# A change to a kernel

A Trainium2 kernel in Tile. Each change is traced through the code before it is run; then its result is given, and at the end why.

## The inputs

From the reference program:

~~~python
D_MODEL = 1024
BATCH = 1
SEQ = 512
DEPTH = 1
PLE_DIM = 256
EPS = 1e-6
SSD_HEADDIM = 64
SSD_INNER = D_MODEL
SSD_HEADS = SSD_INNER // SSD_HEADDIM
SSD_GROUPS = 2
SSD_STATE = 128
SSD_CONV = 4
SSD_CHUNK = 128
SSD_CONV_CH = SSD_INNER + 2 * SSD_GROUPS * SSD_STATE
CONF_CH = D_MODEL
CONF_KERNEL = 31
OFF_XBC = SSD_INNER
OFF_DT = OFF_XBC + SSD_CONV_CH
OFF_GLU = OFF_DT + SSD_HEADS
OFF_GATE = OFF_GLU + 2 * CONF_CH
N_IN = OFF_GATE + 2 * D_MODEL
N_GROUPS = 4
EXPERTS_PER_GROUP = 8
N_EXPERTS = N_GROUPS * EXPERTS_PER_GROUP
TOP_K = 2
D_EXPERT = 512
MOE_BLOCK = 256
kernel_name = 'hybrid_ssd_conformer_hmoe_block'
~~~

The reference program's inputs, by name, type and shape:

~~~text
x: float32 [1, 512, 1024]
p: float32 [1, 1, 512, 256]
norm_mix_g: float32 [1, 1024]
w_in: float32 [1, 1024, 6672]
ssd_conv_w: float32 [1, 4, 1536]
ssd_conv_b: float32 [1, 1536]
ssd_dt_bias: float32 [1, 16]
ssd_a_log: float32 [1, 16]
ssd_d: float32 [1, 16]
ssd_norm_g: float32 [1, 1024]
w_ssd_out: float32 [1, 1024, 1024]
conf_dw_w: float32 [1, 31, 1024]
conf_dw_b: float32 [1, 1024]
conf_ln_g: float32 [1, 1024]
conf_ln_b: float32 [1, 1024]
w_conf_out: float32 [1, 1024, 1024]
w_o: float32 [1, 1024, 1024]
norm_ffn_g: float32 [1, 1024]
router_group_w: float32 [1, 1024, 4]
router_group_b: float32 [1, 4]
router_expert_w: float32 [1, 1024, 32]
router_expert_b: float32 [1, 32]
expert_w_gate: float32 [1, 32, 1024, 512]
expert_w_up: float32 [1, 32, 1024, 512]
expert_w_down: float32 [1, 32, 512, 1024]
norm_ple_g: float32 [1, 1024]
w_ple_gate: float32 [1, 1024, 1024]
w_ple_proj: float32 [1, 256, 1024]
final_norm_g: float32 [1024]
~~~

## The kernel

This version passes the check below. Parts that the changes do not touch are left out, as marked.

~~~python
# ... lines 1 to 4 stand in the diff
from concourse import mybir
from concourse._compat import with_exitstack
F32 = mybir.dt.float32
F32R = mybir.dt.float32r
BF = mybir.dt.bfloat16
I32 = mybir.dt.int32
AF = mybir.ActivationFunctionType
OP = mybir.AluOpType
AX = mybir.AxisListType
D = 1024
T = 512
NT = T // 128
KD = D // 128
EPS = 1e-6
# ... lines 19 to 25 left out
OFF_GATE = OFF_GLU + 2 * D
# ... lines 27 to 33 left out
CK = 31
_CH = {}
_o = 0
for _n, _w in (("mix", 8), ("c4w", 48), ("c4b", 12), ("ssdg", 8), ("dww", 8 * CK), ("dwb", 8),
# ... lines 38 to 42 left out
PLAN = ["1111", "11ss1", "2ss1", "11ss1", "2ss1", "11ss1", "11ss1"]
GROUPS = []
CAP = []
for _g in PLAN:
    _q = []
    for _i, _t in enumerate(_g):
        _b = len(CAP)
        if _t == "s":
            if _q[-1][-1][3] == SL // 2 and _q[-1][-1][2] == 0:
                _q[-1].append((_b, 0, SL // 2, SL // 2))
            else:
                _q.append([(_b, 0, 0, SL // 2)])
            CAP.append(SL // 2)
        else:
            _q.extend([(_b, SL * _m, 0, SL)] for _m in range(int(_t)))
            CAP.append(SL * int(_t))
    GROUPS.append(_q)
assert len(CAP) == NEXP and all(len(_q) == EG for _q in GROUPS)
RANK = [0] * NEXP
# ... lines 62 to 68 stand in the diff
    _CST[_n] = (_o, _w)
    _o += _w
NCST = _o
class Parts:
    def __init__(self, tiles, n):
        self.tiles = tiles
        self.n = n
    def __getitem__(self, i):
        t = self.tiles[i[1] // self.n]
        return t[i[0], i[2]] if self.n == 1 else t[i[0], i[1] % self.n, i[2]]
class Timed:
    def __init__(self, eng, clock, cost):
        self.eng = eng
        self.clock = clock
        self.cost = cost
    def __getattr__(self, name):
        f = getattr(self.eng, name)
        def call(*a, **k):
            o = k["out"] if "out" in k else a[0] if a else None
            if o is not None and hasattr(o, "shape"):
# ... lines 89 to 91 left out
                self.clock[0] += self.cost(n, a)
# ... lines 93 to 104 left out
def tile_hybrid(ctx: ExitStack, tc: tile.TileContext, x, p, chan, rowv, rows, cst, w_in, w_ssd, w_conf, w_o,
# ... lines 106 to 110 left out
    def st(shape, dt, tag, bufs=1):
        return sb.tile(shape, dt, name=tag, tag=tag, bufs=bufs)
    def acc():
        return ps.tile([128, 512], F32, name="acc", tag="acc", bufs=6)
    def acc2():
        return ps.tile([128, 512], F32, name="acc2", tag="acc2", bufs=2)
    def mm(o, a, b, start, stop):
        nc.tensor.matmul(o, a, b, start=start, stop=stop)
        if b.dtype == F32:
            nc.pe[0] += max(0.1, 3 * o.shape[-1] / 2370)
# ... lines 121 to 125 left out
    nc.vector.tensor_scalar(ch("dww", 0, KD * CK), ch("dww", 0, KD * CK), 0.5, None, op0=OP.mult)
    rwv = st([128, rowv.shape[1]], F32, "rowv")
    nc.gpsimd.dma_start(rwv, rowv.to_broadcast([128, rowv.shape[1]]))
    ident = st([128, 128], F32, "ident")
    nc.gpsimd.memset(ident, 0.0)
    nc.gpsimd.affine_select(out=ident, in_=ident, compare_op=OP.not_equal, fill=1.0, base=0,
                            pattern=[[-1, 128]], channel_multiplier=1)
    tri = st([128, 128], F32, "tri")
    nc.gpsimd.memset(tri, 1.0)
    nc.gpsimd.affine_select(out=tri, in_=tri, compare_op=OP.is_ge, fill=0.0, base=0,
# ... lines 136 to 143 stand in the diff
    nc.gpsimd.memset(negm, 0.0)
    nc.gpsimd.affine_select(out=negm, in_=negm, compare_op=OP.is_ge, fill=-1e30, base=0,
                            pattern=[[1, 128]], channel_multiplier=-1)
    negr = st([128, 128], F32R, "negr")
    nc.vector.tensor_copy(negr, negm)
    def junk():
        return st([128, D], BF, "k2", 4)
    def rstd_of(ss, n, w):
        x = st([128, w], F32, "rsx", 2)
        nc.vector.tensor_scalar(x, ss, 1.0 / n, EPS, op0=OP.mult, op1=OP.add)
        i = st([128, w], I32, "rsi")
        nc.vector.tensor_scalar(i, x.bitcast(I32), 1, None, op0=OP.logical_shift_right)
        nc.vector.tensor_scalar(i, i, -1.0, 1597463007.0, op0=OP.mult, op1=OP.add)
        nc.vector.tensor_scalar(x, x, -0.5, None, op0=OP.mult)
        r = st([128, w], F32, "rst", 2)
        y = i.bitcast(F32)
        t = st([128, w], F32, "rsx", 2)
        for _ in range(3):
            nc.vector.tensor_mul(t, y, y)
            nc.vector.tensor_mul(t, t, x)
            nc.vector.scalar_tensor_tensor(r, t, 1.5, y, op0=OP.add, op1=OP.mult)
            y = r
        return r
    def split_t(dsth, dstl, src, g):
        if g is not None:
            nc.scalar.activation(dsth, src, AF.Copy, scale=g)
            nc.vector.scalar_tensor_tensor(dstl, src, g, dsth, op0=OP.mult, op1=OP.subtract)
        else:
            nc.scalar.copy(dsth, src)
            nc.vector.tensor_sub(dstl, src, dsth)
# ... lines 174 to 181 stand in the diff
    state = {"n": 0, "load": 0, "split": 0, "lo": 0, "credit": 0, "top": 0}
    room = {"raw": 4, "H": 0}
    def load(src, pool="raw"):
        loads.append(dict(src=src, pool=pool, users=0))
        return loads[-1]
    def unit(ld, mms, cut=None, cost=0.0):
        if ld is not None:
            if not isinstance(ld, dict):
                ld = load(ld)
            ld["users"] += 1
        units.append(dict(ld=ld, mms=mms, cut=cut, cost=cost))
        return len(units) - 1
    def job(n, f, *a):
        jobs[n].append((f, a))
    tasks = []
    PACE = 1.46
    def task(early, late, cost, f, *a):
        tasks.append((early, late, cost, f, a))
    def pump():
        while state["load"] < len(loads):
            ld = loads[state["load"]]
            if room[ld["pool"]] <= 0:
                return
            room[ld["pool"]] -= 1
            src = ld["src"]()
            t = st([128] + list(src.shape[1:]), F32, ld["pool"], 4 if ld["pool"] == "raw" else 6)
            nc.sync.dma_start(t, src)
            ld["t"] = t
            state["load"] += 1
# ... lines 211 to 215 left out
    def split_hi():
        n = state["split"]
        if n >= len(units):
            return
        state["split"] += 1
        u = units[n]
        ld = u["ld"]
        if ld is None:
            return
        if "t" not in ld:
            pump()
        u["raw"] = ld["t"] if u["cut"] is None else u["cut"](ld["t"])
        u["wh"], u["wl"] = pair_of(n, list(u["raw"].shape))
        nc.scalar.copy(u["wh"], u["raw"])
    def split_lo():
        n = state["lo"]
        if n >= len(units):
            return
        state["lo"] += 1
        u = units[n]
        ld = u["ld"]
        if ld is None:
            return
        nc.vector.tensor_sub(u["wl"], u["raw"], u["wh"])
        ld["users"] -= 1
        if ld["users"] == 0:
            room[ld["pool"]] += 1
# ... lines 243 to 254 stand in the diff
            t = min((t for t in tasks if t[0] <= n), key=lambda t: t[1], default=None)
            if t is None or (state["credit"] <= 0 and t[1] > n):
                break
            tasks.remove(t)
            state["credit"] -= t[2]
            t[3](*t[4])
    def step():
        n = state["n"]
        top = state["top"]
        if n < NB:
            while state["split"] <= min(n + 2, top):
                split()
        else:
            while state["split"] <= min(n + 4, top):
                split_hi()
            while state["lo"] <= min(n + 3, top):
                split_lo()
        pump()
        u = units[n]
        if u["mms"] is not None:
            u["mms"](u["wh"], u["wl"])
        after(u["cost"])
    def idle():
        after(0.0)
    def run(upto=None):
        while state["n"] < (len(units) if upto is None else upto):
            step()
    def block(w, r0, nr, c0, ncol):
        return lambda: w[r0:r0 + nr, c0:c0 + ncol].rearrange("(k p) n -> p k n", p=128)
    P = {}
    def proj(key, w, c0, ah, alo):
        def mms(wh, wl):
# ... lines 287 to 292 stand in the diff
        return unit(block(w, 0, D, c0, 128), mms)
    def tokproj(key, w, ah, alo, n, done=None):
        first = None
        for kb in range(4):
            def mms(wh, wl, kb=kb):
                if kb == 0:
                    P[key, n] = [acc() for _ in range(NT)]
                for c in range(NT):
                    cs = slice(c * 128, (c + 1) * 128)
                    for kk in range(2):
                        k = 2 * kb + kk
                        o = P[key, n][c]
                        mm(o, ah[al, k, cs], wh[:, kk, :], k == 0, False)
                        mm(o, ah[al, k, cs], wl[:, kk, :], False, False)
                        mm(o, alo[al, k, cs], wh[:, kk, :], False, k == KD - 1)
# ... lines 308 to 312 left out
    xl = Parts(halves(F32, (128, 2, D)), 2)
    xn = Parts(halves(F32, (128, 2, D)), 2)
# ... lines 315 to 318 left out
    r0 = rstd_of(ss, D, NT)
    for c in range(NT):
        nc.vector.tensor_scalar(xn[al, c, al], xl[al, c, al], r0[:, c:c + 1], None, op0=OP.mult)
    uh = st([128, KD, T], F32R, "uh")
    ul = st([128, KD, T], F32R, "ul")
    def u_tile(k):
        pt = acc()
        for c in range(NT):
            nc.tensor.transpose(pt[:, c * 128:(c + 1) * 128], xn[al, c, slice(k * 128, (k + 1) * 128)], ident)
        split_t(uh[:, k, :], ul[:, k, :], pt, ch("mix", k))
    cj = [None] * KD
    queues = []
    def fill(n):
        for i in range(n):
# ... lines 333 to 335 left out
            q.pop(0)()
            if not q:
                queues.remove(q)
    def balance():
        nc.dve[0] = max(nc.dve[0], nc.pe[0] - LAG)
        i = 0
        while queues and nc.dve[0] < nc.pe[0] + LEAD:
            q = queues[1 if i % 3 == 1 and len(queues) > 1 else 0]
            q.pop(0)()
# ... lines 345 to 347 left out
    ln = {}
    def late():
        if "late" not in ln:
            t = st([128, 4, T], F32, "H", 6)
            ln["late"] = [t[:, i, :] for i in range(4)]
        return ln["late"]
# ... lines 354 to 358 left out
    def glu(j):
        nb = proj(("b", j), w_in, OFF_GLU + D + 128 * j, uh, ul)
        na = proj(("a", j), w_in, OFF_GLU + 128 * j, uh, ul)
        loc = {}
        def sig():
            g = st([128, CK - 1 + T], F32, "glu", 3)
            nc.gpsimd.memset(g[:, :CK - 1], 0.0)
            nc.scalar.activation(g[:, CK - 1:], P.pop(("b", j)), AF.Tanh, scale=0.5)
            loc["g"] = g
        def mul():
            g = loc["g"]
            nc.vector.scalar_tensor_tensor(g[:, CK - 1:], g[:, CK - 1:], 1.0, P.pop(("a", j)), op0=OP.add, op1=OP.mult)
            def first():
                c = st([128, T], F32, "cj", 9) if j < 6 else late()[j - 6]
                nc.scalar.activation(c, g[:, CK - 1:], AF.Identity, bias=ch("dwb", j),
                                     scale=ch("dww", CK * j + CK - 1))
                cj[j] = c
            def tap(i):
                c = cj[j]
                nc.vector.scalar_tensor_tensor(c, g[:, i:i + T], ch("dww", CK * j + i), c, op0=OP.mult, op1=OP.add)
                if i == CK - 2:
                    live[0] -= 1
                    if "sum" not in ln:
                        ln["sum"] = st([128, T], F32, "cj", 9)
                        nc.vector.tensor_copy(ln["sum"], c)
                    else:
                        nc.vector.tensor_add(ln["sum"], ln["sum"], c)
            n = state["n"] if j < 6 else max(state["n"], XD)
            job(n + 1, first)
            job(n + 2, queues.append, [lambda i=i: tap(i) for i in range(CK - 1)])
        job(nb + 1, room_glu)
        job(nb + 1, sig)
        job(na + 1, mul)
        return nb
# ... lines 393 to 396 left out
    def xbc(j):
        n = proj(("x", j), w_in, OFF_XBC + 128 * j, uh, ul)
        loc = {}
        def head():
            a = st([128, T], F32, "k2", 4)
            nc.scalar.activation(a, P["x", j], AF.Identity, bias=ch("c4b", j), scale=ch("c4w", 4 * j + 3))
            loc["a"] = a
        def conv():
            pt = P.pop(("x", j))
            a = loc["a"]
            for i in range(3):
                s = 3 - i
                nc.vector.scalar_tensor_tensor(a[:, s:], pt[:, :T - s], ch("c4w", 4 * j + i), a[:, s:],
                                               op0=OP.mult, op1=OP.add)
                fill(1)
        def silu():
            a = loc["a"]
            loc["d"] = a if j < 8 else bt[:, j - 8, :] if j < 10 else ct[:, j - 10, :]
            nc.scalar.activation(loc["d"], a, AF.Silu)
        def trans():
            if not xs:
                xs.extend(halves(F32))
            tp = acc()
            for c in range(NT):
                nc.tensor.transpose(tp[:, c * 128:(c + 1) * 128], loc["d"][:, c * 128:(c + 1) * 128], ident)
            loc["t"] = tp
        def out_():
            o = xs[j // 4][:, :, (j % 4) * 128:(j % 4 + 1) * 128] if j < 8 else btok[:, :, j - 8, :]
            nc.scalar.copy(o, loc["t"].rearrange("p (c n) -> p c n", n=128))
        job(n + 1, head)
        job(n + 1, conv)
        job(n + 2, silu)
        if j < 10:
            job(n + 3, trans)
            job(n + 3, out_)
        return n
    z = st([128, NT, D], F32, "Z")
    def z_quarter(i):
        pt = [None, None]
        def mms(kb, wh, wl):
# ... lines 437 to 442 stand in the diff
                    k = 4 * kb + kk
                    mm(o, uh[al, k, cs], wh[:, kk, :], k == 0 and c % 2 == 0, False)
                    mm(o, uh[al, k, cs], wl[:, kk, :], False, False)
                    mm(o, ul[al, k, cs], wh[:, kk, :], False, k == KD - 1 and c % 2 == 1)
        def epi(b):
            nc.scalar.activation(z[:, 2 * b:2 * b + 2, i * 256:(i + 1) * 256],
                                 pt[b].rearrange("p (c n) -> p c n", n=256), AF.Silu)
        for kb in range(2):
            n = unit(block(w_in, kb * 512, 512, i * 256, 256), lambda wh, wl, kb=kb: mms(kb, wh, wl))
        for b in range(2):
            job(n + 1, epi, b)
    dtw = st([128, KD, 16], F32, "k2", 4)
    nc.gpsimd.dma_start(dtw, w_in[:, OFF_DT:OFF_DT + 16].rearrange("(k p) n -> p k n", p=128))
    dtp = st([128, KD, 2, 16], F32R, "m", 2)
    nc.scalar.copy(dtp[:, :, 0, :], dtw)
    nc.vector.tensor_sub(dtp[:, :, 1, :], dtw, dtp[:, :, 0, :])
    S = {}
    W = [128, NT, 16]
    def sm(n, b=1):
        return st(W, F32, n, b)
    def dt0():
        pt = acc()
        for k in range(KD):
            w = dtp[:, k].rearrange("p a n -> p (a n)")
            mm(pt[:32], w, uh[:, k, :], k == 0, False)
            mm(pt[:32], w, ul[:, k, :], False, k == KD - 1)
        dh = st([32, T], F32, "hm")
        nc.scalar.copy(dh, pt[:32])
        sel2 = st([32, 16], F32, "sel2")
        nc.vector.tensor_add(sel2, ident[:32, :16], ident[:32, 16:32])
        S.update(dh=dh, sel2=sel2)
    def dt1():
        p2 = acc()
        for c in range(NT):
            mm(p2[:, c * 16:(c + 1) * 16], S["dh"][:, c * 128:(c + 1) * 128], S["sel2"], True, True)
        raw = sm("et")
        nc.vector.tensor_add(raw, p2[:, :64].rearrange("p (c n) -> p c n", n=16), rwv[:, None, 0:16].to_broadcast(W))
        e = sm("dtx", 4)
        nc.scalar.activation(e, raw, AF.Abs)
        nc.scalar.activation(e, e, AF.Exp, scale=-1.0)
        ea = st([128, 16], F32, "ea")
        nc.scalar.activation(ea, rwv[:, 16:32], AF.Exp)
        S.update(raw=raw, e=e, ea=ea)
    def dt2():
        raw, e = S["raw"], S["e"]
        q = sm("dtx", 4)
        nc.vector.tensor_scalar(q, e, 2.0, None, op0=OP.add)
        nc.vector.reciprocal(q, q)
        s = sm("dtx", 4)
        nc.vector.tensor_mul(s, e, q)
        s2 = sm("dtx", 4)
        nc.vector.tensor_mul(s2, s, s)
        a = sm("nac")
        nc.vector.tensor_scalar(a, s2, 1.0 / 17, 1.0 / 15, op0=OP.mult, op1=OP.add)
        for m in (13, 11, 9, 7, 5, 3, 1):
            nc.vector.tensor_mul(a, a, s2)
            nc.vector.tensor_scalar(a, a, 1.0 / m, None, op0=OP.add)
        nc.vector.tensor_mul(a, a, s)
        nc.vector.tensor_scalar(raw, raw, 0.0, None, op0=OP.max)
        dt = sm("dt")
        nc.vector.scalar_tensor_tensor(dt, a, 2.0, raw, op0=OP.mult, op1=OP.add)
        dta = sm("dtA")
        nc.vector.scalar_tensor_tensor(dta, dt, -1.0, S["ea"][:, None, :].to_broadcast(W), op0=OP.mult, op1=OP.mult)
        hm = st([48, T], F32R, "hm")
        zt = st([48, T], F32, "prev0")
        nc.vector.memset(zt, 0.0)
        nc.vector.tensor_copy(hm, zt)
        sl = st([48, 16], F32R, "selm")
        nc.vector.tensor_add(sl, ident[:48, :16], ident[:48, 32:48])
        S.update(dt=dt, dta=dta, hm=hm, sl=sl)
    def dt3():
        dta = S["dta"]
        fl = dta.rearrange("p c n -> p (c n)")
        pc = acc()
        mm(pc[:, :64], tri, fl, True, True)
        mm(pc[:, 64:128], ones, fl, True, True)
        ph = acc()
        for c in range(NT):
            mm(ph[:16, c * 128:(c + 1) * 128], dta[:, c, :], tri, True, True)
        S.update(pc=pc, ph=ph)
    def dt4():
        dt, dta, hm, pc, ph = S["dt"], S["dta"], S["hm"], S["pc"], S["ph"]
# ... lines 525 to 530 stand in the diff
        wd = sm("wd")
        nc.vector.tensor_add(wd, tot, nac)
        nc.scalar.activation(wd, wd, AF.Exp)
# ... lines 534 to 539 stand in the diff
    yhl = {}
    prev = [None, None]
    def r3(v):
        return v.rearrange("p (h q) -> p h q", q=HD)
    B8 = [128, 8, HD]
    C = [dict() for _ in range(NT)]
    def ssd_cb(c):
        cs = slice(c * 128, (c + 1) * 128)
# ... lines 548 to 550 left out
        cb = st([128, 2, 128], F32, "cb", 2)
        nc.scalar.copy(cb, pcb[:, :256].rearrange("p (g n) -> p g n", n=128))
        C[c]["cb"] = cb
    def ssd_decay(c, q):
        cs = slice(c * 128, (c + 1) * 128)
        pg = acc()
        mm(pg, identr, negr[:, None, :].to_broadcast([128, 4, 128]), True, False)
        for i in range(4):
            hh = 4 * q + i
            mm(pg[:, i * 128:(i + 1) * 128], S["sl"][:, hh:hh + 1].to_broadcast([48, 128]), S["hm"][:, cs],
               False, i == 3)
        m = st([128, 4, 128], F32, "m", 2)
        for i in range(4):
            hh = 4 * q + i
            nc.scalar.activation(m[:, i, :], pg[:, i * 128:(i + 1) * 128], AF.Exp, bias=S["nac"][:, c, hh:hh + 1])
# ... lines 566 to 575 stand in the diff
        for i in range(4):
            hh = 4 * q + i
            mm(C[c]["py", q // 2][:, (hh % 8) * 64:(hh % 8 + 1) * 64], C[c]["m", q][:, i, :],
               xs[hh // 8][:, c, (hh % 8) * 64:(hh % 8 + 1) * 64], True, True)
    def ssd_skip(c):
        y = st([128, D], F32, "k4", 2)
        for g in range(2):
            gs = slice(g * 512, (g + 1) * 512)
            nc.vector.tensor_tensor(r3(y[:, gs]), r3(xs[g][:, c, :]),
                                    rwv[:, 32 + 8 * g:40 + 8 * g, None].to_broadcast(B8), op=OP.mult)
        C[c]["y"] = y
    def ssd_sum(c, g):
        gs = slice(g * 512, (g + 1) * 512)
        nc.vector.tensor_add(C[c]["y"][:, gs], C[c]["y"][:, gs], C[c].pop(("py", g)))
    def ssd_off(c, g):
# ... lines 591 to 594 left out
        for i in range(8):
            nc.scalar.activation(t[:, i * HD:(i + 1) * HD], po[:, i * HD:(i + 1) * HD], AF.Copy,
                                 scale=S["et"][:, c, 8 * g + i:8 * g + i + 1])
        C[c]["off", g] = t
    def ssd_add(c, g):
        gs = slice(g * 512, (g + 1) * 512)
        nc.vector.tensor_add(C[c]["y"][:, gs], C[c]["y"][:, gs], C[c].pop(("off", g)))
    def ssd_state(c, g):
        xw = st([128, T], F32, "k2", 4)
        for i in range(8):
            nc.scalar.activation(xw[:, i * HD:(i + 1) * HD], xs[g][:, c, i * HD:(i + 1) * HD], AF.Copy,
                                 scale=S["wd"][:, c, 8 * g + i:8 * g + i + 1])
        C[c]["xw", g] = xw
    def ssd_carry(c, g):
        pst = acc()
        mm(pst, btok[:, c, g, :], C[c].pop(("xw", g)), True, True)
# ... lines 611 to 613 left out
        else:
            nw = prev[g]
            nc.vector.tensor_tensor(r3(nw), r3(nw), S["cd"][:, c, g * 8:(g + 1) * 8, None].to_broadcast(B8), op=OP.mult)
            nc.vector.tensor_add(nw, nw, pst)
    def ssd_gate(c):
        y = C[c]["y"]
        nc.vector.tensor_mul(y, y, z[:, c, :])
    def ssd_sq(c):
        s1 = st([128, 1], F32, "ss1", 2)
        nc.scalar.activation(junk(), C[c]["y"], AF.Square, accum_out=s1)
        C[c]["r"] = rstd_of(s1, INNER, 1)
    def ssd_scale(c):
        nc.scalar.activation(C[c]["y"], C[c]["y"], AF.Copy, scale=C[c]["r"])
    def ssd_norm(c, k2):
        if not yhl:
            yhl["h"] = Parts(halves(F32R), 4)
            yhl["l"] = Parts(halves(F32R), 4)
        y = C[c]["y"]
        cs = slice(c * 128, (c + 1) * 128)
        pt = acc()
        for kk in range(4):
            k = 4 * k2 + kk
            nc.tensor.transpose(pt[:, kk * 128:(kk + 1) * 128], y[:, k * 128:(k + 1) * 128], ident)
# ... lines 637 to 686 stand in the diff
    def gate_sig1(j):
        if j < 2:
            m1.append(st([128, T], F32, "cj", 9))
        elif j == 2:
            t = st([128, 4, T], F32, "H", 6)
            m1.extend(t[:, i, :] for i in range(4))
        elif j == 6:
            m1.extend(late()[2:])
        nc.scalar.activation(m1[j], P.pop(("g", j)), AF.Tanh, scale=0.5)
    def gate_mul(j):
        nc.vector.scalar_tensor_tensor(m1[j], m1[j], 1.0, P.pop(("o", j)), op0=OP.add, op1=OP.mult)
    gc = {}
    def gate_sig2(j):
        if not gc:
            gc["t"] = st([128, KD, T], F32, "Z")
        nc.scalar.activation(gc["t"][:, j, :], P.pop(("g2", j)), AF.Tanh, scale=0.5)
    def gate_conv(j):
        n = proj(("g2", j), w_in, OFF_GATE + D + 128 * j, uh, ul)
        job(n + 1, gate_sig2, j)
    def gate_ssd(j):
        n = proj(("g", j), w_in, OFF_GATE + 128 * j, uh, ul)
        job(n + 1, gate_sig1, j)
    def ssd_out(j):
        n = proj(("o", j), w_ssd, 128 * j, Late("h"), Late("l"))
# ... lines 711 to 723 stand in the diff
        pm = acc()
        mm(pm, ones, ln["sum"], True, True)
        ln["pm"] = pm
    def ln1(j):
        nc.vector.scalar_tensor_tensor(cj[j], ln["pm"], -1.0 / D, cj[j], op0=OP.mult, op1=OP.add)
        t = ln["sum"] if j == 0 else st([128, T], F32, "k2", 4)
        nc.scalar.activation(t, cj[j], AF.Square)
        ln["sq", j] = t
# ... lines 732 to 743 stand in the diff
            cm["h"] = Parts(halves(F32R), 4)
            cm["l"] = []
        t = st([128, T], F32, "k2", 4)
        nc.vector.tensor_mul(t, cj[j], ln["rs"])
        nc.scalar.activation(t, t, AF.Silu, bias=ch("lnb", j), scale=ch("lng", j))
        nc.scalar.copy(cm["h"][al, j, al], t)
        if j < 6:
            cm["l"].append(st([128, T], F32R, "cj", 9))
        elif j == 6:
            lo = st([128, 4, T], F32R, "H", 6)
            cm["l"].extend(lo[:, i, :] for i in range(2))
        nc.vector.tensor_sub(cm["l"][j], t, cm["h"][al, j, al])
    mx = {}
    def mix_out(j):
        if not mx:
            mx["h"] = st([128, KD, T], F32R, "uh")
            mx["l"] = st([128, KD, T], F32R, "ul")
        sg = gc["t"][:, j, :]
# ... lines 762 to 774 stand in the diff
            if kb == 0:
# ... lines 776 to 781 stand in the diff
                    mm(pt[j], wh[:, kk, js], cm["l"][k], False, False)
                    mm(pt[j], wl[:, kk, js], cm["h"][al, k, al], False, k == KD - 1)
            if kb == 3:
                for j in range(4):
                    P["c", 4 * n + j] = pt[j]
        for kb in range(4):
            i = unit(block(w_conf, kb * 256, 256, n * 512, 512), lambda wh, wl, kb=kb: mms(kb, wh, wl))
# ... lines 789 to 793 left out
    class Mix:
        def __init__(self, key):
            self.key = key
        def __getitem__(self, i):
            return mx[self.key][i]
    hh_ = {}
    def load_h():
        h = st([128, NT, D], F32, "Z")
# ... lines 802 to 804 left out
    NO = len(units)
    tokproj("o2", w_o, Mix("h"), Mix("l"), 0)
    tokproj("o2", w_o, Mix("h"), Mix("l"), 1, lambda c: rout_tok(c))
    job(NO, load_h)
    NB = len(units)
    def add_h(c, n):
        hv = hh_["h"][:, c, n * 512:(n + 1) * 512]
        nc.vector.tensor_add(hv, hv, P["o2", n][c])
    R = {}
    def rout_load():
        gf = st([128, D], F32, "bt")
        nc.gpsimd.dma_start(gf, rows[0:1, :].to_broadcast([128, D]))
        rws = st([128, KD, 36], F32, "glu", 3)
        nc.gpsimd.dma_start(rws, rw.rearrange("(k p) n -> p k n", p=128))
        R.update(gf=gf, rws=rws)
    def rout_scale():
        rws = R["rws"]
        nc.vector.tensor_tensor(rws, rws, ch("ffng", 0, KD)[:, :, None].to_broadcast([128, KD, 36]), op=OP.mult)
# ... lines 823 to 828 left out
    def rout_tr(c, n):
        hv = hh_["h"][:, c, n * 512:(n + 1) * 512]
        pt = acc()
        for k in range(4):
            nc.tensor.transpose(pt[:, k * 128:(k + 1) * 128], hv[:, k * 128:(k + 1) * 128], ident)
# ... lines 834 to 836 left out
    def rout_mm(c, n):
        t = R.pop(("t", c, n))
# ... lines 839 to 843 left out
        t = st([128, 512], F32, "cj", 9)
        nc.vector.tensor_mul(t, hh_["h"][:, c, ns], R["gf"][:, ns])
        R["g", c, n] = t
    def rout_tok(c):
        add_h(c, 1)
        rout_sq(c, 1)
        if c:
# ... lines 851 to 857 stand in the diff
        for t in ("prev1", "hm", "prev0"):
            banks.append([st([128, 512], F32, t), 0])
        CS["t"] = small([128, NCST])
        nc.gpsimd.dma_start(CS["t"], cst)
        CS["zero"] = small([128, 1])
        for n, v in (("tri", tri), ("ones", ones)):
            CS[n] = st([128, 128], BF, "dtx", 4)
# ... lines 865 to 906 left out
    BLK = {(gi, j): q for gi, g in enumerate(GROUPS) for j, q in enumerate(g)}
    PARTS = [[(gj, i) for gj, q in BLK.items() for i, m in enumerate(q) if m[0] == b] for b in range(NEXP)]
# ... lines 909 to 912 left out
    def gu_unit(b, ld, i, q):
        def mms(wh, wl):
            for gj, h_ in PARTS[b]:
# ... lines 916 to 919 left out
                for kk in range(2):
                    k = 2 * q + kk
                    a = stat(XT[gj[0]][k][:, gj[1]], h_, r)
                    mm(o, a, wh[:, kk, :], k == 0, False)
                    mm(o, a, wl[:, kk, :], False, k == KD - 1)
        return unit(ld, mms, lambda t: t[:, 2 * (q % 2):2 * (q % 2) + 2, :], 0.86 * len(PARTS[b]))
    def d_unit(b, ld, f):
        def mms(wh, wl):
            for i, (gj, h_) in enumerate(PARTS[b]):
# ... lines 929 to 936 left out
        return unit(ld, mms, lambda t: t[:, f % 2:f % 2 + 1, :], 0.86 * len(PARTS[b]))
    def evict(gj, h_):
# ... lines 939 to 941 left out
        for i in range(2):
            nc.scalar.copy(UN[gj][i][h_ * 2 * r:(h_ + 1) * 2 * r], PG.pop((gj, h_, i))[:2 * r])
    def hid_tr(gj):
        pt = acc()
        for i, v in enumerate(UN[gj]):
# ... lines 947 to 949 left out
        job(state["n"], hid_act, gj)
    def hid_act(gj):
        pt = UN.pop(gj)
# ... lines 953 to 955 left out
        job(state["n"] + 1, hid_mul, gj)
    def hid_mul(gj):
        t, pt = UN.pop(gj)
        nc.vector.tensor_mul(t, t, pt[:, 256:].rearrange("p (f s) -> p f s", s=SL))
        UN[gj] = t
        job(state["n"] + 1, hid_hi, gj)
    def hid_hi(gj):
        t = UN[gj]
        HS[gj] = []
        for b, _, c0, r in BLK[gj]:
            hs = st([128, 4, 128], F32R, "m", 2)
            if r < SL:
                o = SL // 2 - c0
                nc.gpsimd.tensor_copy(hs.rearrange("p f (a s) -> p f a s", s=SL)[:, :, :, o:o + r],
                                      CS["zero"][:, :, None, None].to_broadcast([128, 4, 2, r]))
            nc.scalar.copy(hs[:, :, c0:c0 + r], t[:, :, c0:c0 + r])
            HS[gj].append(hs)
        job(state["n"] + 1, hid_lo, gj)
    def hid_lo(gj):
        t = UN.pop(gj)
        for hs, (b, _, c0, r) in zip(HS[gj], BLK[gj]):
            nc.vector.tensor_sub(hs[:, :, SL + c0:SL + c0 + r], t[:, :, c0:c0 + r], hs[:, :, c0:c0 + r])
    def hot(gi, j):
        if j == 0:
            G["oh", gi] = st([128, NT, EG * SL], F32R, "raw", 4)
            XT[gi] = [None] * KD
        for b, s0, c0, r in BLK[gi, j]:
            nc.vector.tensor_tensor(G["oh", gi][:, :, j * SL + c0:j * SL + c0 + r],
                                    cs_("slot")[:, None, s0:s0 + r].to_broadcast([128, NT, r]),
                                    R["pos"][:, :, b:b + 1].to_broadcast([128, NT, r]), op=OP.is_equal)
    def disp(gi, k):
# ... lines 987 to 989 left out
        for a, u in enumerate((R["u2h"], R["u2l"])):
# ... lines 991 to 995 left out
    def back(gi, q):
# ... lines 997 to 1000 left out
        t = st([128, T], F32R, "glu", 3)
# ... lines 1002 to 1008 left out
        for i in range(2):
            for b, _, c0, r in BLK[gi, 2 * q + i]:
                rows_ = slice(64 * i + c0, 64 * i + c0 + r)
# ... lines 1012 to 1014 left out
    def y_lo(gj, n):
        half = slice(64 * (gj[1] % 2), 64 * (gj[1] % 2) + 64)
        if n == 0:
            G["tb", gj] = st([128, D], F32, "bt")
        ns = slice(n * 512, (n + 1) * 512)
        nc.scalar.copy(G["tb", gj][half, ns], PY[gj][n][64:])
    def y_sum(gj, n):
        gi, j = gj
        if j % 2 == 0 and n == 0:
            G["s2", gi, j // 2] = st([128, D], F32, "k4", 2)
# ... lines 1025 to 1027 left out
    def pair_hi(gi, q, n):
        s2 = G["s2", gi, q]
        gt = G["gt", gi, q]
        if n == 0:
            G["y", gi, q] = (st([128, D], F32R, ["ct", "k4"][q], [1, 2][q]),
                             st([128, D], F32R, ["btok", "raw"][q], [1, 4][q]))
        a, b = G["y", gi, q]
        ns = slice(n * 512, (n + 1) * 512)
        nc.scalar.activation(a[:, ns], s2[:, ns], AF.Copy, scale=gt)
    def pair_lo(gi, q, n):
# ... lines 1038 to 1041 left out
        nc.vector.scalar_tensor_tensor(b[:, ns], s2[:, ns], gt, a[:, ns], op0=OP.mult, op1=OP.subtract)
    def combine(gi, c, n):
# ... lines 1044 to 1049 left out
        job(state["n"], comb_add, gi, c, n)
    def comb_add(gi, c, n):
        hv = hh_["h"][:, c, n * 512:(n + 1) * 512]
        nc.vector.tensor_add(hv, hv, G.pop(("po", gi, c, n)))
# ... lines 1054 to 1058 left out
    def p_tr(k):
        pt = acc()
        for c in range(NT):
            nc.tensor.transpose(pt[:, c * 128:(c + 1) * 128], pj["p"][:, c, k * 128:(k + 1) * 128], ident)
# ... lines 1063 to 1066 left out
    def p_unit(ld, n):
        def mms(wh, wl):
            for c in range(NT):
# ... lines 1070 to 1076 left out
                nc.scalar.activation(pj["o", c, n], pt, AF.Copy, scale=0.5)
        return unit(ld, mms, lambda t: t[:, :, n * 512:(n + 1) * 512], 5.2)
# ... lines 1079 to 1084 left out
    def downs(b):
        nonlocal combined
        ld = [load(lambda i=i: kp(weights(ed, b))[:, 2 * i:2 * i + 2, :], "H") for i in range(2)]
        for f in range(4):
            n = d_unit(b, ld[f // 2], f)
        for i, (gj, h_) in enumerate(PARTS[b]):
            if h_ < len(BLK[gj]) - 1:
                continue
# ... lines 1093 to 1112 left out
    for b in range(NEXP):
# ... lines 1114 to 1116 left out
        first = len(units)
        if todisp is not None:
            for k in range(KD):
# ... lines 1120 to 1130 left out
        for i, (gj, h_) in enumerate(PARTS[b]):
# ... lines 1132 to 1142 left out
    ld = load(lambda: kp(w_pp), "H")
    p_unit(ld, 0)
    for bb in waiting:
        downs(bb)
    p_unit(ld, 1)
    for i in range(5 + (NB + 1 - len(units)) % 5):
        unit(None, None)
    NC = len(units)
# ... lines 1151 to 1155 left out
    def e_rstd(cs):
        t = st([128, len(cs)], F32, "rst", 2)
        nc.vector.tensor_add(t, E["ss"][:, cs[0]:cs[-1] + 1, 0], E["ss"][:, cs[0]:cs[-1] + 1, 1])
        return rstd_of(t, D, len(cs))
    def e_all():
        E["r"] = e_rstd(range(NT))
        nc.vector.tensor_scalar(E["r"], E["r"], 0.5, None, op0=OP.mult)
    def e_tr(k):
        if k == 0:
            E["h"] = st([128, KD, T], F32R, "uh")
            E["l"] = st([128, KD, T], F32R, "ul")
        pt = acc()
        for c in range(NT):
            nc.tensor.transpose(pt[:, c * 128:(c + 1) * 128], hh_["h"][:, c, k * 128:(k + 1) * 128], ident)
        split_t(E["h"][:, k, :], E["l"][:, k, :], pt, ch("pleg", k))
    def e_mm(n, c, k, wh, wl):
# ... lines 1172 to 1175 left out
        mm(o, E["l"][:, k, cs], wh, False, k == KD - 1)
    def e_gate(c, n):
        ns = slice(n * 512, (n + 1) * 512)
        sg = st([128, T], F32, "k2", 4)
        nc.scalar.activation(sg, P["pg", n][c], AF.Tanh, scale=E["r"][:, c:c + 1])
        nc.vector.scalar_tensor_tensor(sg, sg, 1.0, pj["o", c, n], op0=OP.add, op1=OP.mult)
# ... lines 1182 to 1188 left out
    def e_out(c, r):
        w = r.shape[1]
        for i in range(w):
            o = st([128, D], F32, "k4", 2)
            b = c - w + 1 + i
            for n in range(2):
                ns = slice(n * 512, (n + 1) * 512)
                nc.vector.scalar_tensor_tensor(o[:, ns], hh_["h"][:, b, ns], r[:, i:i + 1], E["gf"][:, ns],
                                               op0=OP.mult, op1=OP.mult)
                if c == NT - 1 or n:
                    cols = ns if c == NT - 1 else slice(0, D)
                    nc.sync.dma_start(out[b * 128:(b + 1) * 128, cols], o[:, cols])
    def e_unit(ld, n, kb):
        def mms(wh, wl):
            if n == 0:
                if kb == 0:
                    P["pg", 0] = [acc() for _ in range(NT)]
                for c in range(NT):
                    for kk in range(2):
                        e_mm(0, c, 2 * kb + kk, wh[:, kk, :], wl[:, kk, :])
# ... lines 1209 to 1213 left out
            for c in range(NT):
                P["pg", 1][c] = acc()
                for k in range(KD):
# ... lines 1217 to 1222 left out
        return unit(ld, mms, lambda t: t[:, 2 * (kb % 2):2 * (kb % 2) + 2, :])
    NE = len(units)
    for n in range(2):
        ld = [load(lambda i=i, n=n: kp(w_pg)[:, 4 * i:4 * i + 4, n * 512:(n + 1) * 512], "H") for i in range(2)]
        for kb in range(4):
            e_unit(ld[kb // 2], n, kb)
# ... lines 1229 to 1232 left out
    split()
    for k in range(KD):
        u_tile(k)
    split()
    state["top"] = len(units) - 1
# ... lines 1238 to 1249 left out
    R["u2h"] = st([128, NT, D], F32R, "uh")
    R["u2l"] = st([128, NT, D], F32R, "ul")
    ssum = small([128, NT])
    nc.vector.tensor_add(ssum, R["ss"][:, :, 0], R["ss"][:, :, 1])
    rs = rstd_of(ssum, D, NT)
    def u2(n, c):
        ns = slice(n * 512, (n + 1) * 512)
        t = R.pop(("g", c, n))
        nc.scalar.activation(R["u2h"][:, c, ns], t, AF.Copy, scale=rs[:, c:c + 1])
        nc.vector.scalar_tensor_tensor(R["u2l"][:, c, ns], t, rs[:, c:c + 1], R["u2h"][:, c, ns],
                                       op0=OP.mult, op1=OP.subtract)
    lg = small([128, NT, 36])
    nc.vector.tensor_tensor(lg, R["pl"][:, :NT * 36].rearrange("p (c n) -> p c n", n=36),
                            rs[:, :, None].to_broadcast([128, NT, 36]), op=OP.mult)
    nc.vector.tensor_tensor(lg, lg, rwv[:, None, 48:84].to_broadcast([128, NT, 36]), op=OP.add)
    desc = cs_("desc")[:, None, :]
    def argmax1(v, n):
# ... lines 1267 to 1270 left out
        nc.vector.tensor_tensor(e, v, mx_.to_broadcast(w), op=OP.is_equal)
        nc.vector.tensor_tensor(e, e, desc[:, :, PER - n:].to_broadcast(w), op=OP.mult)
        m2 = small([128, NT, 1])
        nc.vector.tensor_reduce(m2, e, axis=AX.X, op=OP.max)
        nc.vector.tensor_tensor(e, e, m2.to_broadcast(w), op=OP.is_equal)
# ... lines 1276 to 1279 left out
    nc.vector.tensor_sub(ge, gl, gm.to_broadcast(W4))
    nc.scalar.activation(ge, ge, AF.Exp)
    gsb = gs[:, :, :, None].to_broadcast(W48)
    t48 = small(W48)
    nc.vector.tensor_tensor(t48, lg[:, :, NGRP:].rearrange("p c (g i) -> p c g i", i=PER), gsb, op=OP.mult)
    ein = small(W8)
    nc.vector.tensor_reduce(ein, t48.rearrange("p c g i -> p c i g"), axis=AX.X, op=OP.add)
    m1v, s1h = argmax1(ein, PER)
    ein2 = small(W8)
    nc.vector.scalar_tensor_tensor(ein2, s1h, -1e38, ein, op0=OP.mult, op1=OP.add)
# ... lines 1290 to 1320 left out
    def order1():
# ... lines 1322 to 1328 left out
        key = small([N2, 1])
        nc.vector.tensor_reduce(key, vs, axis=AX.X, op=OP.add)
        perm = small([N2, N2])
        nc.vector.tensor_scalar(perm, cs_("rank")[:N2], key, None, op0=OP.is_equal)
# ... lines 1333 to 1358 left out
        nc.vector.tensor_tensor(g8, s1h, w1.to_broadcast(W8), op=OP.mult)
        nc.vector.tensor_tensor(ein2, s2h, w2.to_broadcast(W8), op=OP.mult)
# ... lines 1361 to 1502 left out
        py = [acc2(), acc2()]
# ... lines 1504 to 1516 left out
        nc.scalar.activation(ya, s2, AF.Copy, scale=gt)
# ... lines 1518 to 1588 left out
def kernel(**inputs):
# ... lines 1590 to 1593 left out
    args = [nc.dram_tensor(n, arrays[n].shape, mybir.dt.from_np(arrays[n].dtype), kind="ExternalInput").ap()
            for n in _INS]
    args.append(nc.dram_tensor("out", (T, D), F32, kind="ExternalOutput").ap())
# ... lines 1597 to 1600 left out
~~~

## The check

Each version is built for the chip and then run in the instruction-level simulator with its race detector on. The run must end, and the outputs must be finite and agree with the reference within bounds. A version can fail by a data race, a semaphore race, a deadlock, NaN or inf, wrong values, a read of memory that it has not written, or a refusal by the build. The simulator fills memory that was never written with NaN and refuses most reads of bytes that still belong to an earlier tile. Tile gives a tile its slot at its first write; tiles of one tag take their slots in the order in which the code first writes them, while other ready work may be reordered; a deadlock over slots is found when the kernel is built.

## Change 1, to the kernel above

~~~diff
--- before.py
+++ after.py
@@ -1,4 +1,5 @@
 from collections import defaultdict
+import math
 from contextlib import ExitStack
 import concourse.bass as bass
 import concourse.tile as tile
@@ -62,7 +63,13 @@
 for _i, _b in enumerate(sorted(range(NEXP), key=lambda b: (b >= NFIX, -CAP[b], b))):
     RANK[_b] = _i
 _CST = {}
-SEQ = "u4 g0 u5 g1 u6 g2 g3 g4 g5 u7 g6 g7 c0 c1 o0 o1 o2 o3 o4 o5 o6 o7 c2 c3 ln c4 c5 c6 c7"
+TUNE = dict(
+    seq="u0 x8 x9 x10 u1 x11 x0 x1 u2 x2 x3 x4 u3 x5 x6 x7 ssd z0 z1 z2 z3 u4 g0 u5 g1 u6 g2 g3 g4 g5 u7 g6 g7 c0 c1 "
+        "o0 o1 o2 o3 o4 o5 o6 o7 c2 c3 ln c4 c5 c6 c7",
+    dt=[0, 1, 3, 6, 7], stride=4, lag=4, lead=0,
+    cb=0, skip=4, decay=[0, 1, 2, 3], mix=[1, 2, 3, 4], diag=[2, 3, 4, 5], sum=[5, 6], off=[4, 5], state=[4, 5],
+    add=[5, 6], carry=[5, 6], gate=7, sq=7, scale=8, norm=[9, 10],
+    ln1=[1, 1, 1, 1, 2, 2, 2, 2], lna=[2, 2, 2, 2, 3, 3, 3, 3], ln2=3, lnr=3, ln3=[3, 3, 4, 4, 5, 5, 6, 6])
 _o = 0
 for _n, _w in (("slot", 2 * SL), ("desc", PER), ("sel", NEXP), ("rank", 2 * NEXP), ("addv", NEXP),
                ("eid", 1), ("cap", NEXP), ("cap0", NEXP), ("i2", SL)):
@@ -136,8 +143,6 @@
                             pattern=[[1, 128]], channel_multiplier=-1)
     ones = st([128, 128], F32, "ones")
     nc.gpsimd.memset(ones, 1.0)
-    epst = st([128, 1], F32, "epst")
-    nc.gpsimd.memset(epst, EPS)
     identr = st([128, 128], F32R, "identr")
     nc.vector.tensor_copy(identr, ident)
     negm = st([128, 128], F32, "k2", 4)
@@ -174,8 +179,8 @@
     def halves(dt, shape=(128, 4, T)):
         return [st(list(shape), dt, "H", 6) for _ in range(2)]
     al = slice(None)
-    LAG = 4.0
-    LEAD = 0.0
+    LAG = TUNE["lag"]
+    LEAD = TUNE["lead"]
     units = []
     loads = []
     jobs = defaultdict(list)
@@ -243,12 +248,17 @@
     def split():
         split_hi()
         split_lo()
-    def after(cost):
-        n = state["n"]
+    def issue(n):
         while jobs.get(n):
             f, a = jobs[n].pop(0)
             f(*a)
         balance()
+    def mid():
+        issue(state["n"] - 0.5)
+    def after(cost):
+        n = state["n"]
+        issue(n - 0.5)
+        issue(n)
         state["n"] = n + 1
         state["credit"] = min(state["credit"] + PACE - cost, PACE)
         while True:
@@ -287,6 +297,8 @@
             pt = acc()
             P[key] = pt
             for k in range(KD):
+                if k == KD // 2:
+                    mid()
                 mm(pt, wh[:, k, :], ah[al, k, al], k == 0, False)
                 mm(pt, wh[:, k, :], alo[al, k, al], False, False)
                 mm(pt, wl[:, k, :], ah[al, k, al], False, k == KD - 1)
@@ -437,6 +449,8 @@
             if kb == 0:
                 pt[:] = [acc(), acc()]
             for c in range(NT):
+                if c == 2:
+                    mid()
                 cs = slice(c * 128, (c + 1) * 128)
                 o = pt[c // 2][:, (c % 2) * 256:(c % 2 + 1) * 256]
                 for kk in range(4):
@@ -525,6 +539,7 @@
         acs = pc[:, :64].rearrange("p (c n) -> p c n", n=16)
         tot = pc[:, 64:128].rearrange("p (c n) -> p c n", n=16)
         nac = sm("nac")
+        ld = sm("dtx", 4)
         nc.vector.tensor_scalar(nac, acs, -1.0, None, op0=OP.mult)
         et = sm("et")
         nc.scalar.activation(et, acs, AF.Exp)
@@ -534,6 +549,9 @@
         nc.vector.tensor_mul(wd, wd, dt)
         cd = sm("cd")
         nc.scalar.activation(cd, tot, AF.Exp)
+        nc.vector.tensor_scalar(ld, dt, 1e-37, None, op0=OP.max)
+        nc.scalar.activation(ld, ld, AF.Ln)
+        nc.vector.tensor_add(nac, nac, ld)
         nc.scalar.copy(hm[0:16], ph[:16])
         nc.vector.tensor_sub(hm[32:48], ph[:16], hm[0:16])
         S.update(nac=nac, et=et, wd=wd, cd=cd)
@@ -566,10 +584,8 @@
         C[c]["m", q] = m
     def ssd_mix(c, q):
         m = C[c]["m", q]
-        for i in range(4):
-            hh = 4 * q + i
-            nc.vector.scalar_tensor_tensor(m[:, i, :], m[:, i, :], S["dt"][:, c, hh:hh + 1], C[c]["cb"][:, hh // 8, :],
-                                           op0=OP.mult, op1=OP.mult)
+        g = q // 2
+        nc.vector.tensor_tensor(m, m, C[c]["cb"][:, g:g + 1, :].to_broadcast([128, 4, 128]), op=OP.mult)
     def ssd_diag(c, q):
         if q % 2 == 0:
             C[c]["py", q // 2] = acc2()
@@ -637,50 +653,32 @@
         for kk in range(4):
             k = 4 * k2 + kk
             split_t(yhl["h"][al, k, cs], yhl["l"][al, k, cs], pt[:, kk * 128:(kk + 1) * 128], ch("ssdg", k))
-    for j in range(4):
-        n = glu(j)
-        for i in range(3):
-            xbc((3 * j + i + 8) % 12)
-        if j == 1:
-            for i, f in ((0, dt0), (1, dt1), (3, dt2), (6, dt3), (7, dt4)):
-                job(n + 3 + i, f)
     class Late:
         def __init__(self, key):
             self.key = key
         def __getitem__(self, i):
             return yhl[self.key][i]
     def chunk(c, n):
-        job(n, ssd_cb, c)
-        for q in range(4):
-            if q >= 2:
-                job(n + q, ssd_diag, c, q - 2)
-            job(n + q, ssd_decay, c, q)
-            if q >= 1:
-                job(n + q, ssd_mix, c, q - 1)
-        job(n + 4, ssd_diag, c, 2)
-        job(n + 4, ssd_mix, c, 3)
-        job(n + 4, ssd_skip, c)
-        job(n + 5, ssd_diag, c, 3)
-        for g in range(2):
-            if c > 0:
-                job(n + 4 + g, ssd_off, c, g)
-                job(n + 5 + g, ssd_add, c, g)
-            if c < NT - 1:
-                job(n + 4 + g, ssd_state, c, g)
-                job(n + 5 + g, ssd_carry, c, g)
-        job(n + 5, ssd_sum, c, 0)
-        job(n + 6, ssd_sum, c, 1)
-        b = max(n + 7, f0 + 9)
-        for i, f in enumerate((ssd_gate, ssd_sq, ssd_scale)):
-            job(b + i // 2, f, c)
-        job(b + 2, ssd_norm, c, 0)
-        job(b + 3, ssd_norm, c, 1)
-    f0 = len(units)
-    XD = f0 + 17
-    for c in range(NT):
-        chunk(c, f0 + 4 * c)
-    for i in range(4):
-        z_quarter(i)
+        js = []
+        for name, f in (("cb", ssd_cb), ("skip", ssd_skip), ("decay", ssd_decay), ("mix", ssd_mix), ("diag", ssd_diag),
+                        ("sum", ssd_sum), ("off", ssd_off), ("state", ssd_state), ("add", ssd_add),
+                        ("carry", ssd_carry), ("gate", ssd_gate), ("sq", ssd_sq), ("scale", ssd_scale),
+                        ("norm", ssd_norm)):
+            if (name in ("off", "add") and c == 0) or (name in ("state", "carry") and c == NT - 1):
+                continue
+            o = TUNE[name]
+            if isinstance(o, list):
+                js.extend((n + v, f, (c, i)) for i, v in enumerate(o))
+            else:
+                js.append((n + o, f, (c,)))
+        b = js[[j[1] for j in js].index(ssd_gate)][0]
+        for i, (o, f, a) in enumerate(js):
+            if f in (ssd_gate, ssd_sq, ssd_scale, ssd_norm):
+                js[i] = o + max(0, ZD + 1 - b), f, a
+        return js
+    def step_jobs(js):
+        for o, f, a in sorted(js, key=lambda j: j[0]):
+            job(o, f, *a)
     def free(n, pool="H"):
         room[pool] += n
     m1 = []
@@ -711,13 +709,23 @@
         job(n + 1, gate_mul, j)
         if j == KD - 1:
             job(n, free, 1)
-    KIND = {"g": gate_ssd, "c": gate_conv, "u": glu, "o": ssd_out}
-    NLN = None
-    for w in SEQ.split():
-        if w == "ln":
-            NLN = len(units)
-        else:
-            KIND[w[0]](int(w[1]))
+    KIND = {"g": gate_ssd, "c": gate_conv, "u": glu, "o": ssd_out, "x": xbc, "z": z_quarter}
+    seq = TUNE["seq"].split()
+    at = {}
+    n = 0
+    for w in seq:
+        at[w] = n
+        n += {"z": 2, "u": 2}.get(w[0], 1) if w not in ("ssd", "ln") else 0
+    f0, NLN = at["ssd"], at["ln"]
+    ZD = max(at["z%d" % i] for i in range(4)) + 1
+    js = [(at["x3"] + o, f, ()) for o, f in zip(TUNE["dt"], (dt0, dt1, dt2, dt3, dt4))]
+    for c in range(NT):
+        js.extend(chunk(c, f0 + c * TUNE["stride"]))
+    XD = math.ceil(max(j[0] for j in js if j[1] in (ssd_diag, ssd_skip)))
+    step_jobs(js)
+    for w in seq:
+        if w not in ("ssd", "ln"):
+            KIND[w[0]](int(w[1:]))
     def ln0():
         while queues:
             fill(2)
@@ -732,12 +740,19 @@
     def ln_add(j):
         if j == 0:
             ln["pv"] = acc()
-        mm(ln["pv"], ones, ln.pop(("sq", j)), j == 0, j == KD - 1)
+        t = ln.pop(("sq", j))
+        for c in range(NT):
+            mm(ln["pv"][:, c:c + 1], t[:, c * 128:(c + 1) * 128], ones[:, 0:1], j == 0 and c == 0,
+               j == KD - 1 and c == NT - 1)
     def ln2():
-        rs = st([128, T], F32, "hm")
-        nc.scalar.activation(rs, ln["pv"], AF.Sqrt, bias=epst, scale=1.0 / D)
-        nc.vector.reciprocal(rs, rs)
-        ln["rs"] = rs
+        r = rstd_of(ln["pv"][:, :NT], D, NT)
+        t = st([128, NT, 128], F32, "hm")
+        w = [128, NT, 128]
+        nc.vector.tensor_tensor(t, ident[:, None, :].to_broadcast(w), r[:, :, None].to_broadcast(w), op=OP.mult)
+        ln["rd"] = t
+    def ln_rs():
+        ln["rs"] = acc()
+        mm(ln["rs"], ones, ln["rd"].rearrange("p c n -> p (c n)"), True, True)
     cm = {}
     def ln3(j):
         if j == 0:
@@ -762,13 +777,11 @@
         nc.vector.scalar_tensor_tensor(sg, sg, 1.0, P.pop(("c", j)), op0=OP.add, op1=OP.mult)
         nc.vector.tensor_add(sg, sg, m1[j])
         split_t(mx["h"][al, j, al], mx["l"][al, j, al], sg, 0.5)
-    job(NLN, ln0)
-    for j in range(KD):
-        job(NLN + 1 + j // 4, ln1, j)
-        job(NLN + 2 + j // 4, ln_add, j)
-    job(NLN + 3, ln2)
-    for j in range(KD):
-        job(NLN + 3 + j // 2, ln3, j)
+    js = [(NLN, ln0, ()), (NLN + TUNE["ln2"], ln2, ()), (NLN + TUNE["lnr"], ln_rs, ())]
+    for name, f in (("ln1", ln1), ("lna", ln_add), ("ln3", ln3)):
+        js.extend((NLN + v, f, (j,)) for j, v in enumerate(TUNE[name]))
+    rank = [ln0, ln1, ln_add, ln2, ln_rs, ln3]
+    step_jobs(sorted(js, key=lambda j: rank.index(j[1])))
     def conv_out(n):
         pt = []
         def mms(kb, wh, wl):
@@ -776,6 +789,8 @@
                 pt.extend(acc2() if n == 0 and i < 2 else acc() for i in range(4))
             for kk in range(2):
                 k = 2 * kb + kk
+                if kk == 1:
+                    mid()
                 for j in range(4):
                     js = slice(j * 128, (j + 1) * 128)
                     mm(pt[j], wh[:, kk, js], cm["h"][al, k, al], k == 0, False)
@@ -851,7 +866,7 @@
             rout_tr(c - 1, 1)
         rout_g(c, 1)
     def table(f):
-        nc.scalar.activation(st([128, 1], F32, "ss1", 2), epst, f)
+        nc.scalar.activation(st([128, 1], F32, "ss1", 2), ones[:, 0:1], f)
     banks = []
     CS = {}
     def rout_small():
~~~

### Trace

1. Hunks in order.
- `import math`; `SEQ` becomes `TUNE`, a word list plus offsets.
- `epst` is removed. `LAG` and `LEAD` keep their values, 4 and 0.
- `after` is split into `issue(n - 0.5)` and `issue(n)`. `mid()` enters `proj`, `z_quarter` and `conv_out`.
- `dt4`: a new `ld` (tag `dtx`), with Ln of dt added into `nac`.
- `ssd_mix`: one multiply of `m` [128,4,128] by a broadcast `cb`.
- The unit loop, `chunk`, and the job registration are rewritten. Jobs of ssd, dt and ln come from `TUNE` through `step_jobs`.
- LayerNorm: `ln_add` makes [128,1] columns, `ln2` uses `rstd_of`, and `ln_rs` broadcasts through a PSUM tile.
- `table` reads `ones[:, 0:1]`.

2. Unit numbers. Words u and z count 2, x counts 1. This gives u0=0, x8=2, x9=3, x10=4, u1=5, x11=7, x0=8, x1=9, u2=10, x2=12, x3=13, x4=14, u3=15, x5=17, x6=18, x7=19, `ssd`=20, z0=20, z1=22, z2=24, z3=26, u4=28. `glu` makes two units, `xbc` one, `z_quarter` two (`for kb in range(2)`), so `at` agrees with `len(units)`. The x order is that of the old `(3*j+i+8)%12`.

3. dt jobs. `TUNE["dt"]` gives 13, 14, 16, 19, 20. Does `dt4` at 20 precede the first decay at 20? `js` begins with the dt jobs and `sorted` by `j[0]` is stable, so `dt4` comes first. In `dt4`, `ld` is the fifth `dtx` tile; slot 0 held `e`, last read in `dt2` at 16. `wd` is formed from `nac` before the log is added, and `wd` is multiplied by dt itself, so dt is not counted twice. The decay bias carries ln dt, which replaces the dt factor in `ssd_mix`. The value is floored at 1e-37, so Ln is finite.

4. Ring `m`, two slots. At offset 2 of a chunk the order is now decay 2, mix 1, diag 0; before, diag 0 came first. Does the third `m` tile wait for ever? Its ScalarE write needs the slot of `m0`, whose last reader is the matmul of `ssd_diag(c, 0)`. That matmul needs mix 0 (offset 1), `xs` and an `acc2` tile, none of which depends on decay 2's activation. So there is no cycle.

5. Readiness of `xs`. Diag q=0 at 22 reads the columns of x0 and x1, written at units 11 and 12. Diag q=3 at 25 reads x6 and x7; x7 is unit 19 with `out_` at 22. `ssd_skip` at 24 reads both halves, also after 22. `XD` = ceil(20+12+5) = 37, the old `f0 + 17`.

6. Registration order matters now: `step_jobs(js)` runs before `for w in seq: ... KIND[...]`. Within any one unit number, ssd jobs therefore stand ahead of jobs registered by `xbc` or `z_quarter`. Where does an ssd job read something made at the same number? The candidate is `z`, read by `ssd_gate`.

7. The numbers for `z`. `z_quarter(3)` makes units 26 and 27; its loop leaves n=27, and `job(n + 1, epi, b)` puts both `epi` calls at 28. They write `z[:, 2*b:2*b+2, 768:1024]`. `ZD = max(at[z]) + 1 = 27`. For chunk 0, gate is 20+7=27, so b=27 and the shift is `max(0, 27 + 1 - 27) = 1`, putting `ssd_gate(0)` and `ssd_sq(0)` at 28. The removed code used `max(n + 7, f0 + 9)` = 29, one unit after the epilogue.

8. Order inside `jobs[28]`. `job` appends and `issue` does `jobs[n].pop(0)`. `ssd_gate(0)` was appended by `step_jobs`; `epi(0)` and `epi(1)` of z3 are appended later, in the KIND loop. Does `mid()` rescue this? It issues only `state["n"] - 0.5`, and no printed job has a half key. Thus `nc.vector.tensor_mul(y, y, z[:, 0, :])` is emitted when quarters 0, 1 and 2 are written (units 22, 24, 26) and columns 768 to 1023 of c=0 are not. Tile derives dependencies from emission order, so the later `epi` becomes a write after this read, not a producer of it. The schedule cannot turn that around.

9. Could those bytes have held anything good? `z` is declared with tag `Z` before the units run, and its printed writers are only the `epi` calls. The other printed `Z` tiles, `gc["t"]` and `h`, come later. The 256 columns are never-written memory, filled with NaN. If the read were not refused, they would pass into `y`, then the Square sum and `rstd_of`, spoiling chunk 0's 128 tokens. Chunks 1 to 3 gate at 31, 35 and 39, after 28, and are sound.

10. The LayerNorm part. Ranks put `ln1` 4..7 ahead of `ln_add` 0..3 at NLN+2. The `k2` ring has four slots, and `ln1(5)` waits for `ln_add(1)`, a PE read that does not depend on it; no cycle. In `ln_add` only j=0, c=0 has start. The Trainium skill's PSUM page says `first_mm` clears the bits of the whole bank over the quadrants written, so columns 1 to 3 overwrite at j=0 and accumulate after. `ln_rs` multiplies all-ones by ident·r, which gives r per token on every partition; its [128,512] fp32 output is one bank. `ln3` reads `ln["rs"]` as its only PSUM input, on VectorE, which is legal. `ln_rs` ranks before `ln3` at NLN+3.

11. `epst`. Its two printed readers were `ln2` and `table`, both changed; `ones` is set by the early memset. In `ssd_mix`, the operands are both SBUF tiles of shape [128,4,128] after the broadcast, which is legal.

12. Weighing. The rings and LayerNorm close. The one finding is certain on every schedule: `ssd_gate(0)` at unit 28 is emitted ahead of the z3 `epi` at unit 28 and reads `z[:, 0, 768:1024]` unwritten. The root is a read of never-written memory; its symptom may also be named as NaN. The forecast is a failure by such a read.

Verdict before the run: it reads memory that it has not written, or goes out of bounds (chance of passing: 4 in 100).

### Result

The version read memory that it had not written, or went out of bounds.

~~~text
RuntimeError: Attempt to read data for sbuf tensor Z_130 (id: 32) accessed memory that's partially uninitialized
~~~

## Trying a fix

Steps 7 to 9 hold: the partially uninitialized `Z_130` is most likely `z`, read by `ssd_gate(0)` at 28 ahead of `epi`. `ZD` names z3's second unit, 27, not its epilogue's number; one more restores 29 and leaves the registration order alone.

~~~diff
--- before.py
+++ after.py
@@ -718,5 +718,5 @@
         n += {"z": 2, "u": 2}.get(w[0], 1) if w not in ("ssd", "ln") else 0
     f0, NLN = at["ssd"], at["ln"]
-    ZD = max(at["z%d" % i] for i in range(4)) + 1
+    ZD = max(at["z%d" % i] for i in range(4)) + 2
     js = [(at["x3"] + o, f, ()) for o, f in zip(TUNE["dt"], (dt0, dt1, dt2, dt3, dt4))]
     for c in range(NT):
~~~

`ZD` becomes 28, so chunk 0 gates at 29, after both `epi` calls of 28; later chunks do not move. Its last norm and `ssd_skip(2)` meet at 32, where the stable sort puts chunk 0 first, so the `k4` ring closes. At 29 `junk()` joins chunk 1's four `k2` tiles, but no reader waits on a later one. A fault hidden in the rewritten LayerNorm is the remaining risk. Chance of passing: 85 in 100.

The patched version passed the check.

The pass confirms the cure: chunk 0's gate, scale and norms return to 29, 30, 31 and 32, their numbers in the removed code, and no check is loosened. The patched version was not run on a chip. Given up is only that chunk 0's gate, square, scale and norms come one unit earlier; no other printed place needs mending to pass the check. The try's "most likely" rested on a tile name that `gc["t"]` and `h` share; the patch moves only those jobs of chunk 0, so its pass bears `z` out. The try's four `k2` tiles of chunk 1 include two of `ssd_off`, whose allocation stands in left-out lines; only the two of `ssd_state` are printed.

## Why change 1 failed

`jobs[28]` is emitted in the order of registration, and a producer emitted after its reader does not feed it. The first part comes from `append` and `pop(0)` in the code, the second from how Tile tracks accesses, in the order in which the code issues them. Before the change, the term `f0 + 9` protected these lines. The removed code also registered the chunk jobs ahead of those of `z_quarter`, so for this pair only the gate's number changed, from 29 to 28.

A chip would be harmed too (not run). The gate would multiply by whatever those 256 columns held, never by silu of z.

The trace in hindsight. The forecast was right, and so was its cause. Steps 7 and 8 decided it, on the collision at 28 and the list order. Both hold on recount, with the epilogue at 28, the shift of 1 and the old 29. Of the two orders that step 6 names, only the one against `xbc` is new. The patched version keeps the same `m` ring order, `ld` tile, `k2` ring in the LayerNorm and LayerNorm columns, so its pass settles those doubts for the check and settles nothing for the chip. Step 11 speaks only of the printed readers of `epst`; left-out lines could have held another, and the build went through without one.

To carry over. When jobs keyed by unit number get new numbers or are registered in a new order, check that no reader has a smaller key than its producer, and for every pair that shares a key check which is appended first. A bound that only reaches the producer's own number is enough only if the producer is registered earlier.
